# A change to a kernel

A Trainium2 kernel in raw Bass. Each change is traced through the code before it is run; then its result is given, and at the end why.

## The inputs

From the reference program:

~~~python
D_MODEL = 1024
BATCH = 1
SEQ = 256
DEPTH = 2
N_META = 16
D_RNN = D_MODEL
LRU_HEADS = 16
LRU_HEAD_DIM = D_RNN // LRU_HEADS
CONV_A = 4
LRU_C = 8.0
D_CONV = D_MODEL
CONV_B = 3
N_GROUPS = 4
EXPERTS_PER_GROUP = 8
N_EXPERTS = N_GROUPS * EXPERTS_PER_GROUP
TOP_K = 2
D_EXPERT = D_MODEL // 2
BLK = 128
N_MIXERS = 2
N_A_LAYERS = (DEPTH + 1) // 2
N_B_LAYERS = DEPTH // 2
ALPHA = (2.0 * DEPTH) ** 0.25
BETA = (8.0 * DEPTH) ** -0.25
LN_EPS = 1e-5
SSM_GROUP = 16
N_GROUPS_2 = D_MODEL // SSM_GROUP
SSM_STATE = 64
DT_MIN = 1e-3
DT_MAX = 1e-1
N_HEADS = 8
QK_NOPE = 128
QK_ROPE = 64
V_HEAD = 128
Q_LORA = 384
KV_LORA = 256
ROPE_THETA = 10000.0
Q_BLOCK = 128
SM_SCALE = (QK_NOPE + QK_ROPE) ** -0.5
NEG_INF = -1e30
D_FF = 4 * D_MODEL
N_A_LAYERS_2 = DEPTH // 2
N_B_LAYERS_2 = DEPTH - N_A_LAYERS_2
DN_ALPHA = (2 * DEPTH) ** 0.25
DN_BETA = (8 * DEPTH) ** -0.25
RMS_EPS = 1e-6
_drawn_inputs = setup_inputs
def setup_inputs(seed=0):
    out = dict(first_inputs(seed))
    for name, value in second_inputs(seed + 1).items():
        if name != "x":
            out[name + "_2"] = value
    return out
def setup_inputs(seed=0):
    import zlib
    import numpy as np
    out = dict(_drawn_inputs(seed))
    spreads = {}
    factors = {'lru_conv_b': 3.752,
     'lru_b_a': 8.0,
     'lru_b_i': 8.0,
     'moe_b_group': 8.0,
     'moe_b_expert': 7.02,
     'ssm_lam_re_2': 64.0,
     'ssm_lam_im_2': 45.768,
     'ssm_log_dt_2': 46.848,
     'ssm_b_re_2': 63.936,
     'ssm_b_im_2': 64.0,
     'ssm_c_re_2': 64.0,
     'ssm_c_im_2': 64.0,
     'kv_norm_g_2': 8.0,
     'q_norm_g_2': 8.0}
    for name, (base, spread) in spreads.items():
        noise = np.random.default_rng([zlib.crc32(name.encode()), seed]).standard_normal(out[name].shape)
        drawn = base * np.exp(spread * noise) if base else spread * noise
        out[name] = __import__('jax').numpy.asarray(drawn.astype(out[name].dtype))
    for name, factor in factors.items():
        out[name] = (out[name] * factor).astype(out[name].dtype)
    return out
~~~

## The kernel

This version passes the check below. Parts that the changes do not touch are left out, as marked.

~~~python
from contextlib import ExitStack
import math
import numpy as np
import concourse.bass as bass
from concourse import mybir
F32 = mybir.dt.float32
I32 = mybir.dt.int32
U32 = mybir.dt.uint32
ALU = mybir.AluOpType
ACT = mybir.ActivationFunctionType
AX = mybir.AxisListType
P = 128
D = 1024
DC = D // P
NMETA = 16
SEQ = 256
T = NMETA + SEQ
BLOCKS = [(0, NMETA), (NMETA, P), (NMETA + P, P)]
ALPHA = 4.0 ** 0.25
LN_EPS = 1e-5
RMS_EPS = 1e-6
NG, EPG = 4, 8
NE = NG * EPG
DE = D // 2
CAP = 32
ROUND_ROWS = NE * CAP
MAX_ROUNDS = -(-T // CAP)
SLOT = 4096
NSLOT = 6
GROUP = 4
NGRP = NE // GROUP
PREP_AT = {4: 2, 5: 3, 8: 4, 9: 5, 12: 6, 13: 7, 16: 8, 17: 9, 20: 10, 21: 11}
LH, LHD = 16, 64
CONV_A, CONV_B = 4, 3
SG, SC, SS = 64, 16, 64
ST = SG * SS // P
HEADS, NOPE, ROPE, VH = 8, 128, 64, 128
QL, KVL = 384, 256
SM_SCALE = (NOPE + ROPE) ** -0.5
DFF = 4 * D
BIG = 1.0e30
ROUNDER = 1.5 * 2.0 ** 23
TWO_PI = 2.0 * math.pi
PI2_A = 6.28125
PI2_B = float(np.float32(np.round((TWO_PI - PI2_A) * 2.0 ** 21) / 2.0 ** 21))
PI2_C = TWO_PI - PI2_A - PI2_B
PI_IN = 3.1415925
def first_and_second_block(nc, a, out):
    rot_dram = nc.dram_tensor("s5_rotations", [4, P, SLOT], F32).ap()
    ctx = ExitStack()
    with ctx:
# ... lines 52 to 54 left out
        ln_blocks = {"mix0": [0, 1, 2], "ffn0": [1, 2], "mix1": [1, 2], "ffn1": [1, 2],
                     "s5": [1, 2], "mlp0": [1, 2], "mla": [1, 2], "mlp1": [1, 2]}
        ln_order = list(ln_blocks)
        shared, base = {}, {}
        def share(kind, counts):
            total = 0
            for name, n in counts:
                shared[name], base[name] = kind, total
                total += n
        for kind in ("var", "sd", "normed"):
            share(kind, [(f"{n}_{kind}", len(b)) for n, b in ln_blocks.items()])
        for kind in ("turned", "hT"):
            share(kind, [(f"x_{kind}", 6)] + [(f"{n}_{kind}", 2 * len(b)) for n, b in ln_blocks.items()])
        share("mixed", [(f"{n}_mixed", len(b)) for n, b in ln_blocks.items() if not n.startswith("ffn")])
        share("piece", [(f"{n}_piece", 7 if n.startswith("mlp") else 1) for n in ln_blocks if not n.startswith("ffn")])
        for kind in ("gate_up", "silu", "hid_ready", "hid_turned", "hidT_ready", "down", "y_ready", "weights_in_slots",
                     "combined"):
            share(kind, [(f"{kind}{l}", NE) for l in range(2)])
# ... lines 73 to 75 left out
        for kind in ("logits", "choice", "ranks", "totals", "glog", "gexp", "vdiff", "vexp", "choices_ready",
                     "choices_turned", "choices_flat", "choices_spread", "spread_out", "rounds_known"):
            share(kind, [(f"{kind}{l}", 1) for l in range(2)])
        share("masked", [(f"masked{l}", 3 - l) for l in range(2)])
        for kind in ("ff_proj", "ff_relu", "ff_sq"):
            share(kind, [(f"{kind}{l}", DFF // P) for l in range(2)])
# ... lines 82 to 87 left out
        share("evacuated", [("lru_evac", 16), ("sc_cg_out", 8), ("s5_g", 8), ("glu_sig", 8)])
        share("left_ready", [("lru_z", 8), ("sc_z", 8), ("s5_y", 8), ("glu_done", 8), ("oT", 8)])
        share("gated", [("lru_conv", 8), ("sc_gated", 8), ("s5_rotated", ST)])
        share("projected", [("lru_proj", 16), ("sc_cg", 8), ("glu_proj", 8)])
# ... lines 92 to 94 left out
        def S(name):
            name = shared.get(name, name)
            if name not in sems:
                sems[name] = nc.alloc_semaphore(name)
            return sems[name]
        def nth(name, count):
            return S(name), base.get(name, 0) + count
# ... lines 102 to 104 left out
        hT = sb("hT", [P, DC, T])
# ... lines 106 to 110 left out
        before = sb("before", [P, P])
# ... lines 112 to 125 left out
        meta_h = sb("meta_h", [P, DC, NMETA])
# ... lines 127 to 130 left out
        ps = ctx.enter_context(nc.psum_tensor("ps", [P, 8, 512], F32))
# ... lines 132 to 146 left out
        def cols(w, c0, n):
            return w[:, c0:c0 + n].rearrange("(k p) n -> p k n", p=P)
# ... lines 149 to 151 left out
        def add(name, source, over):
            plan.append((name, source, over))
        lw, lo = a["lru_w_in"][0], a["lru_w_out"][0]
        for i, (n, c0) in enumerate((("lru_x0", D), ("lru_x1", D + 512), ("lru_y0", 0), ("lru_y1", 512))):
            add(n, cols(lw, c0, 512), ("lru_proj", 4 * i + 4))
# ... lines 157 to 163 left out
        for hf in range(2):
            for n, c0 in (("cg", D), ("v", 2 * D), ("bg", 0)):
                add(f"sc_{n}{hf}", cols(sw, c0 + 512 * hf, 512), (f"sc_{n}", 4 * hf + 4))
        add_rows("sc_out", so, 2, "mix1", 2)
        add("experts1", None, None)
        for t in range(4):
            add(f"s5_rot{t}", rot_dram[t], ("s5_summed", 8 * t + 8))
        gw, go = a["ssm_w_glu_2"][0], a["ssm_w_out_2"][0]
        for hf in range(2):
            add(f"glu_v{hf}", cols(gw, 512 * hf, 512), ("glu_proj", 4 * hf + 4))
            add(f"glu_g{hf}", cols(gw, D + 512 * hf, 512), ("glu_proj", 4 * hf + 4))
        add_rows("s5_out", go, 2, "s5", 2)
        def add_mlp(layer):
            for j in range(8):
# ... lines 178 to 184 stand in the diff
            add(f"q_b{j}", cols(a["q_w_b_2"][0], 768 * j, 768), ("q_rope", 2))
        add_rows("attn_out", a["attn_w_o_2"][0], 2, "mla", 2)
        add_mlp(1)
        place, turn, at = {}, {}, 0
        expert_at = {}
        turns = [0] * NSLOT
        holder = [None] * NSLOT
        free_when = {}
        for name, _, over in plan:
            if name.startswith("experts"):
                six = [(at + j) % NSLOT for j in range(6)]
# ... lines 196 to 205 left out
                for b in range(2):
                    for kind, s in order[b]:
                        holder[s] = (("down" if kind == "down" else "gate_up") + name[-1], NE - 1 + b)
            else:
                s = at % NSLOT
# ... lines 211 to 213 left out
                at += 1
        def slot_wait(eng, name):
            eng.wait_ge(loaded[place[name]], 16 * (turn[name] + 1))
        def slot_view(name, k, n):
            return ring[:, place[name], 0:k * n].rearrange("p (k n) -> p k n", k=k)
# ... lines 219 to 237 left out
        TC = SEQ + CONV_B - 1
        sc_cg = [region(260 * b, TC) for b in range(2)]
        sc_cv = [region(520 + 260 * b, TC) for b in range(2)]
        sc_a = region(1040, SEQ)
        sc_z = region(1300, DC, SEQ)
        xT = [region(1024 * b, DC, P) for b in range(2)]
        meta_rows = region(1024, 1024)[0:NMETA]
# ... lines 245 to 267 left out
        ff = region(0, DFF // P, SEQ)
# ... lines 269 to 274 left out
        ckv = region(9472, 2, KVL + ROPE)
        cq = region(10112, 2, QL)
        ckvT = region(10880, KVL // P, SEQ)
        cqT = region(11392, QL // P, SEQ)
        cos_t = region(12160, 2, ROPE // 2)
        sin_t = region(12224, 2, ROPE // 2)
        ang = region(12288, 2, ROPE // 2)
        angk = region(12352, 2, ROPE // 2)
        qr_in = region(12416, HEADS, ROPE)
        qr_rot = region(12928, HEADS, ROPE)
# ... lines 285 to 290 left out
        inv_f = region(15168, ROPE // 2)
        g_kv = region(15200, KVL)
        g_q = region(15456, QL)
        qr_rot_b = [qr_rot, qr_in]
        kr2 = region(15840, 2, 2, ROPE)
        block = ctx.enter_context(nc.Block())
        ln_rows = {
            "mix0": (a["ln_g"][0, 0:1], a["ln_b"][0, 0:1]), "ffn0": (a["ln_g"][0, 1:2], a["ln_b"][0, 1:2]),
            "mix1": (a["ln_g"][1, 0:1], a["ln_b"][1, 0:1]), "ffn1": (a["ln_g"][1, 1:2], a["ln_b"][1, 1:2]),
            "s5": (a["ln_mix_g_2"][0:1], a["ln_mix_b_2"][0:1]), "mlp0": (a["ln_ffn_g_2"][0:1], a["ln_ffn_b_2"][0:1]),
# ... lines 301 to 309 left out
        def _(sp):
# ... lines 311 to 313 left out
            def load_experts(l, name):
                order, before_ = expert_at[name]
                w = {"gate": a["moe_w_gate"][l], "up": a["moe_w_up"][l], "down": a["moe_w_down"][l]}
                def load_pair(e, step, first):
                    for b in range(2):
                        for kind, s in order[b]:
                            src = w[kind][e + b]
                            if kind == "down":
                                src = src.rearrange("(q p) n -> p q n", p=P)
                                dst = ring[:, s, :].rearrange("p (q n) -> p q n", q=4)
                            else:
                                src = src.rearrange("(p k) n -> p (k n)", k=DC)
                                dst = ring[:, s, :]
                            if first:
                                slot_free(free_when[name][s])
                            else:
                                sp.wait_ge(*nth(("down" if kind == "down" else "gate_up") + str(l), step * 2 + (b - 1)))
                            sp.dma_start(dst, src).then_inc(loaded[s], 16)
# ... lines 332 to 336 left out
                with sp.If(rounds > 1):
                    sp.wait_ge(*nth(f"down{l}", NE))
                    with sp.Fori(1, rounds) as r:
                        with sp.Fori(0, NE) as e:
                            n = (r - 1) * NE + e
                            sp.wait_ge(*nth(f"more_slots{l}", n + 1))
                            for kind, s in (("gate", 0), ("up", 1), ("down", 2)):
                                src = w[kind][e]
                                if kind == "down":
                                    src = src.rearrange("(q p) n -> p q n", p=P)
                                    dst = ring[:, s, :].rearrange("p (q n) -> p q n", q=4)
                                else:
                                    src = src.rearrange("(p k) n -> p (k n)", k=DC)
                                    dst = ring[:, s, :]
                                sp.dma_start(dst, src).then_inc(S(f"more_loaded{l}"), 16)
# ... lines 352 to 354 left out
            for b, (t0, n) in enumerate(BLOCKS):
                src = a["meta_tokens"] if b == 0 else a["x"][0, t0 - NMETA:t0 - NMETA + n, :]
# ... lines 357 to 364 left out
            for i, w in enumerate((a["lru_w_a"][0], a["lru_w_i"][0])):
# ... lines 366 to 369 left out
            for name, src, _ in plan:
# ... lines 371 to 381 left out
                dst = ring[:, s, 0:n]
                if len(src.shape) == 3:
                    dst = dst.rearrange("p (k n) -> p k n", k=src.shape[1])
                sp.dma_start(dst, src).then_inc(loaded[s], 16)
            for b in (1, 2):
                sp.wait_ge(*nth("mlp1_normed", b))
                t0 = BLOCKS[b][0] - NMETA
                sp.dma_start(out[0, t0:t0 + P, :], hres[:, b, :]).then_inc(S("stored"), 16)
            sp.wait_ge(*nth("stored", 32))
        @block.gpsimd
        def _(pool):
# ... lines 393 to 411 left out
            nc.gpsimd.affine_select(out=first_rows[:, :], in_=ones[:, 0:1], compare_op=ALU.is_gt, fill=0.0,
                                    base=NMETA, pattern=[[0, 1]], channel_multiplier=-1).then_inc(S("consts"), 1)
# ... lines 414 to 420 left out
            def broadcast_rows(n):
                g, b = ln_rows[n]
                i = ln_order.index(n)
                if i > 0:
                    prev = ln_order[i - 1]
                    pool.wait_ge(*nth(f"{prev}_normed", len(ln_blocks[prev])))
                for dst, src in ((gain_bc, g), (bias_bc, b)):
                    pool.dma_start(dst[0:1, :], src).then_inc(S("rows_loaded"), 16)
                pool.wait_ge(*nth("rows_loaded", 32 * (i + 1)))
                for dst in (gain_bc, bias_bc):
                    nc.gpsimd.partition_broadcast(dst, dst[0:1, :], P).then_inc(S("rows_ready"), 1)
            def load_s5():
                for i, src in enumerate((a["ssm_lam_re_2"][0], a["ssm_lam_im_2"][0])):
                    pool.dma_start(pre[0:SG, i, :], src).then_inc(S("s5_loaded"), 16)
                pool.dma_start(pre[0:SG, 2, 0:1], a["ssm_log_dt_2"][0].rearrange("(g o) -> g o", o=1)).then_inc(S("s5_loaded"), 16)
                for dst, src in ((s5_br, a["ssm_b_re_2"][0]), (s5_bi, a["ssm_b_im_2"][0])):
                    pool.dma_start(dst[0:SS, :].rearrange("p (g c) -> p g c", c=SC),
                                   src.rearrange("g p c -> p g c")).then_inc(S("s5_loaded"), 16)
                for i, src in enumerate((a["ssm_c_re_2"][0], a["ssm_c_im_2"][0])):
# ... lines 440 to 445 left out
            broadcast_rows("ffn0")
# ... lines 447 to 453 left out
            def s5_by_sine(s):
                b = s % 2
                name = f"s5_rot{s // 8}"
                if s % 8 == 0:
                    slot_wait(pool, name)
# ... lines 459 to 473 left out
            broadcast_rows("mlp0")
# ... lines 475 to 478 left out
            pool.wait_ge(*nth("mlp0_normed", 2))
            for dst, src, n in ((inv_f, a["inv_freq"], ROPE // 2), (g_kv, a["kv_norm_g_2"], KVL), (g_q, a["q_norm_g_2"][0], QL)):
                pool.dma_start(dst[0:1, :], src.rearrange("(o n) -> o n", o=1)).then_inc(S("attn_rows"), 16)
            pool.wait_ge(*nth("attn_rows", 48))
            for dst in (inv_f, g_kv, g_q):
                nc.gpsimd.partition_broadcast(dst, dst[0:1, :], P).then_inc(S("attn_bc"), 1)
            broadcast_rows("mlp1")
        @block.tensor
        def _(pe):
            def transposes(n, blocks, hold, only=None, bank=0):
                for i, b in enumerate(blocks):
                    if only is not None and i != only:
                        continue
                    m = BLOCKS[b][1]
                    pe.wait_ge(*nth(hold, i + 1)) if hold else pe.wait_ge(*nth(f"x_loaded{b}", 16))
                    for h in range(2):
                        j = 2 * i + h
                        if j >= 2:
                            pe.wait_ge(*nth(f"{n}_hT", j - 1))
                        for c in range(4):
                            mm = pe.transpose(ps[:, bank + j % 2, c * P:c * P + m], hres[0:m, b, (4 * h + c) * P:(4 * h + c + 1) * P],
                                              ident[0:m, 0:m])
                        mm.then_inc(S(f"{n}_turned"), 1)
            def project(name, c, bank, t0, n, sem_):
                w = slot_view(name, DC, 512)
                for k in range(DC):
# ... lines 505 to 510 stand in the diff
                    m = BLOCKS[b][1]
                    t0 = BLOCKS[b][0] - t_off
                    w = slot_view(pieces[p_], 4, D)
                    for k in range(4):
                        kk = 4 * p_ + k
                        for hf in range(2):
                            mm = pe.matmul(ps[0:m, 2 + 2 * b + hf, :], left[:, kk, t0:t0 + m],
                                           w[:, k, 512 * hf:512 * hf + 512], start=(kk == 0), stop=(kk == 4 * last + 3))
                    return mm
                for p_ in range(last - 1):
                    slot_wait(pe, pieces[p_])
# ... lines 522 to 524 left out
                for b in blocks:
                    slot_wait(pe, pieces[last - 1])
# ... lines 527 to 529 left out
                    slot_wait(pe, pieces[last])
                    piece(last, b).then_inc(S(f"{n}_mixed"), 1)
            def gate_up(x, bank, g):
                gu = ring[:, g:g + 2, :].rearrange("p u (k n) -> p k u n", k=DC)
                for k in range(DC):
                    for q in range(4):
                        mm = pe.matmul(ps[32 * q:32 * q + 32, bank, 0:256].rearrange("p (u n) -> p u n", u=2),
                                       x[:, k, :], gu[:, k, :, P * q:P * q + P], start=(k == 0), stop=(k == DC - 1))
                return mm
            def down(hT_, bank, s):
                w = ring[:, s, :].rearrange("p (k n) -> p k n", k=4)
                for k in range(4):
                    for q in range(4):
                        mm = pe.matmul(ps[32 * q:32 * q + 32, bank, 0:256], hT_[:, 32 * k:32 * k + 32],
                                       w[:, k, 256 * q:256 * q + 256], start=(k == 0), stop=(k == 3))
                return mm
            def dispatch(blocks, k0, n, bank, width):
                for k in range(k0, k0 + n):
                    for i, b in enumerate(blocks):
                        m = BLOCKS[b][1]
                        mm = pe.matmul(ps[:, bank, width * (k - k0):width * (k - k0) + width], hres[0:m, b, P * k:P * k + P],
                                       one_hot[0:m, i, 0:width], start=(i == 0), stop=(i == len(blocks) - 1), skip_group_check=True)
                return mm
            def combine(l, w, y, wm, first):
                for b in (1, 2):
                    t0 = BLOCKS[b][0] - (0 if l == 0 else NMETA)
                    for q in range(4):
                        r = slice(32 * q, 32 * q + 32)
                        mm = pe.matmul(ps[:, q, SEQ * (b - 1):SEQ * b], w[r, t0:t0 + P], y[r, :],
# ... lines 559 to 583 left out
            def moe(l):
                blocks = moe_blocks[l]
                nb = len(blocks)
                def logits(i):
                    b = blocks[i]
                    t0, m = BLOCKS[b]
                    out_ = ps[0:m, 7, 36 * i:36 * i + 36]
                    for k in range(DC):
                        pe.matmul(out_, hT[:, k, t0:t0 + m], w_route[:, l, k, :], start=(k == 0 and b == 1), stop=False,
# ... lines 593 to 598 left out
                for i in range(nb):
                    transposes(f"mix{l}", blocks, f"mix{l}_normed", only=i)
                    if blocks[i] == 2:
                        pe.wait_ge(*nth(f"mix{l}_hT", 2 * i))
# ... lines 603 to 605 left out
                pe.wait_ge(*nth(f"mix{l}_hT", 2 * nb))
# ... lines 607 to 622 left out
                for i, b in enumerate(blocks):
                    m = BLOCKS[b][1]
                    at = BLOCKS[b][0] - (0 if l == 0 else NMETA)
                    mm = pe.transpose(ps[0:4, 4, at:at + m], choices[0:m, i, :], ident[0:m, 0:m])
# ... lines 627 to 637 left out
                for e in range(NE):
# ... lines 639 to 668 left out
                    if l == 0 and e == 0:
                        pe.wait_ge(*nth("meta_rows", 1))
                        for c in range(DC):
                            mm = pe.transpose(ps[:, 6, NMETA * c:NMETA * c + NMETA], meta_rows[:, P * c:P * c + P], ident[0:NMETA, 0:NMETA])
# ... lines 673 to 712 left out
            for j in range(16):
# ... lines 714 to 716 left out
                if j % 4 == 0:
                    slot_wait(pe, name)
                project(name, j % 4, 2 + j % 4, 0, T, "lru_proj")
                if j == 1:
                    pe.wait_ge(*nth("gates_loaded", 64))
                    pe.wait_ge(*nth("par_ready", 1))
                if 2 <= j < 10:
                    lru_gates(j - 2)
            pe.wait_ge(*nth("lru_evac", 16))
            pe.wait_ge(*nth("lru_sig", DC))
            pe.wait_ge(*nth("lru_z", DC))
            rows_out("mix0", [0, 1, 2], ["lru_out0", "lru_out1"], lru_y, 0)
            moe(0)
            for name in ("meta_sum", "meta_square"):
# ... lines 731 to 743 stand in the diff
                    if m >= 2:
                        pe.wait_ge(*nth("sc_z", m - 1))
                    bank = 2 + 3 * (m % 2) + i
                    t0, n = (t_first, TC) if kind != "bg" else (NMETA, SEQ)
                    project(name, m % 4, bank, t0, n, f"sc_{kind}")
            pe.wait_ge(*nth("sc_z", DC))
            rows_out("mix1", [1, 2], ["sc_out0", "sc_out1"], sc_z, NMETA)
            moe(1)
            transposes("ffn1", [1, 2], "ffn1_normed", bank=6)
            pe.wait_ge(*nth("ffn1_hT", 4))
            pe.wait_ge(*nth("maps_ready", 1))
            mp = maps
            def s5_in(s0):
                for s in (s0, s0 + 1):
                    if s >= 4:
                        pe.wait_ge(*nth("s5_rotated", s - 3))
                for i in range(2):
                    for s in (s0, s0 + 1):
                        m, j = s // 4, s % 4
                        r = slice(32 * j, 32 * j + 32)
                        mm = pe.matmul(ps[:, s % 4, SEQ * i:SEQ * i + SEQ], mp[r, i, m, :], hT[r, m, NMETA:T],
# ... lines 765 to 791 left out
            for m in range(DC):
                for i, kind in enumerate("vg"):
                    name = f"glu_{kind}{m // 4}"
                    if m % 4 == 0:
                        slot_wait(pe, name)
                    if m >= 2:
                        pe.wait_ge(*nth("glu_done", m - 1))
                    w = slot_view(name, DC, 512)
                    for k in range(DC):
                        mm = pe.matmul(ps[:, 2 * (m % 2) + i, 0:SEQ], w[:, k, P * (m % 4):P * (m % 4) + P], s5_g[:, k, :],
                                       start=(k == 0), stop=(k == DC - 1))
# ... lines 803 to 812 stand in the diff
                    if c >= 4:
                        pe.wait_ge(*nth(f"ff_relu{layer}", c - 3))
                    project(name, c % 4, 2 + c % 4, NMETA, SEQ, f"ff_proj{layer}")
# ... lines 816 to 827 stand in the diff
                    mm.then_inc(S("latent"), 1)
            pe.wait_ge(*nth("kv_normed", 2))
            for k in range(KVL // P):
                for b in range(2):
                    mm = pe.transpose(ps[:, 0, 256 * k + P * b:256 * k + P * b + P], ckv[:, b, P * k:P * k + P], ident[:, :])
            mm.then_inc(S("ckv_turned"), 1)
            pe.wait_ge(*nth("q_normed", 2))
            for k in range(2):
                for b in range(2):
                    mm = pe.transpose(ps[:, 1, 256 * k + P * b:256 * k + P * b + P], cq[:, b, P * k:P * k + P], ident[:, :])
            for b in range(2):
                mm = pe.transpose(ps[:, 6, P * b:P * b + P], cq[:, b, 2 * P:3 * P], ident[:, :])
            mm.then_inc(S("cq_turned"), 1)
            pe.wait_ge(*nth("ckvT", 1))
            slot_wait(pe, "kv_b")
            wkv = slot_view("kv_b", 2, HEADS * (NOPE + VH)).rearrange("p k (h n) -> p k h n", h=HEADS)
# ... lines 844 to 850 left out
            for b in range(2):
                for hh in range(2):
                    bank = (7, 0, 1, 6)[2 * b + hh]
                    for k in range(2):
                        mm = pe.matmul(ps[:, bank, :].rearrange("p (h n) -> p h n", h=4), ckvT[:, k, P * b:P * b + P],
                                       wkv[:, k, 4 * hh:4 * hh + 4, NOPE:NOPE + VH], start=(k == 0), stop=(k == 1))
                    mm.then_inc(S("values"), 1)
            for h in range(HEADS):
                name = f"q_b{h // 4}"
                if h % 4 == 0:
                    slot_wait(pe, name)
                w = slot_view(name, 3, 768).rearrange("p k (h n) -> p k h n", h=4)
# ... lines 863 to 869 left out
            for b in range(2):
                bank = (7, 0)[b]
                pe.wait_ge(*nth("values_out", b + 1))
                for hh in range(2):
                    w = slot_view(f"q_b{hh}", 3, 768).rearrange("p k (h n) -> p k h n", h=4)
                    for k in range(3):
                        mm = pe.matmul(ps[:, bank, 256 * hh:256 * hh + 256].rearrange("p (h n) -> p h n", h=4),
                                       cqT[:, k, P * b:P * b + P], w[:, k, :, NOPE:NOPE + ROPE],
# ... lines 878 to 927 left out
            rows_out("mla", [1, 2], ["attn_out0", "attn_out1"], oT, NMETA)
            mlp(1, "mla")
        @block.scalar
        def _(act):
# ... lines 932 to 937 left out
            def evac_turned(n, blocks, bank=0, only=None):
                for i, b in enumerate(blocks):
                    if only is not None and i != only:
                        continue
                    t0, m = BLOCKS[b]
                    for h in range(2):
                        j = 2 * i + h
                        act.wait_ge(*nth(f"{n}_turned", j + 1))
                        A(hT[:, 4 * h:4 * h + 4, t0:t0 + m], ps[:, bank + j % 2, :].rearrange("p (c n) -> p c n", c=4)[:, :, 0:m],
                          ACT.Copy).then_inc(S(f"{n}_hT"), 1)
            def deviations(n, only=None):
                for i, b in enumerate(ln_blocks[n]):
                    if only is not None and i != only:
                        continue
                    m = BLOCKS[b][1]
                    act.wait_ge(*nth(f"{n}_var", i + 1))
                    A(mean_var[0:m, i, 2:3], mean_var[0:m, i, 1:2], ACT.Sqrt, bias=eps_t[0:m, 0:1]).then_inc(S(f"{n}_sd"), 1)
# ... lines 955 to 966 left out
            def moe(l):
# ... lines 968 to 970 left out
                deviations(f"mix{l}")
                evac_turned(f"mix{l}", blocks)
# ... lines 973 to 977 left out
                for h in range(2):
                    act.wait_ge(*nth(f"dispatched{l}", h + 1))
                    A(xT[0][:, 4 * h:4 * h + 4, :], ps[:, 6 - h, :].rearrange("p (k s) -> p k s", k=4), ACT.Copy)\
                        .then_inc(S(f"xT_ready{l}"), 1)
                act.wait_ge(*nth(f"choices_turned{l}", 1))
                A(flat[:, 0:nt], ps[0:4, 4, 0:nt], ACT.Copy).then_inc(S(f"choices_flat{l}"), 1)
                act.wait_ge(*nth(f"choices_spread{l}", 1))
                A(spread[:, :, 0:nt], ps[:, 0:4, 0:nt], ACT.Copy).then_inc(S(f"spread_out{l}"), 1)
                for e in range(NE):
# ... lines 987 to 990 left out
                    A(hidT[b], ps[:, 4 + b, 256:256 + P], ACT.Copy).then_inc(S(f"hidT_ready{l}"), 1)
                    if j >= 2 and g + 1 < NGRP:
                        h = j - 2
                        act.wait_ge(*nth(f"dispatched{l}", 2 * g + 3 + h))
                        A(xT[(g + 1) % 2][:, 4 * h:4 * h + 4, :], ps[:, 6, :].rearrange("p (k s) -> p k s", k=4), ACT.Copy)\
                            .then_inc(S(f"xT_ready{l}"), 1)
                    if l == 0 and e == 0:
                        act.wait_ge(*nth("meta_turned", 1))
                        A(meta_h[:, :, :], ps[:, 6, 0:DC * NMETA].rearrange("p (c t) -> p c t", c=DC), ACT.Copy).then_inc(S("meta_out"), 1)
# ... lines 1000 to 1002 left out
                with act.If(rounds > 1):
                    with act.Fori(1, rounds) as r:
                        with act.Fori(0, NE) as e:
                            n = (r - 1) * NE + e
                            act.wait_ge(*nth(f"more_dispatched{l}", n + 1))
                            A(xT[0][:, :, 0:CAP], ps[:, 6, 0:DC * CAP].rearrange("p (k s) -> p k s", k=DC), ACT.Copy)\
# ... lines 1009 to 1012 left out
                            A(hidT[0], ps[:, 4, 256:256 + P], ACT.Copy).then_inc(S(f"more_hidT{l}"), 1)
                act.end_ifs()
                deviations(f"ffn{l}", only=0)
                if l == 0:
                    act.wait_ge(*nth("meta_squared", 1))
                    A(meta_acc[:, 2, :], ps[:, 5, 0:NMETA], ACT.Sqrt, scale=1.0 / D, bias=eps_t[:, 0:1]).then_inc(S("meta_sd"), 1)
                evac_turned(f"ffn{l}", blocks[-2:], bank=6, only=0)
                deviations(f"ffn{l}", only=1)
                evac_turned(f"ffn{l}", blocks[-2:], bank=6, only=1)
            evac_turned("x", [0, 1, 2])
# ... lines 1023 to 1030 left out
            for j in range(DC):
                act.wait_ge(*nth("lru_proj", j + 1))
                A(lru_x[:, j, PAD_A:PAD_A + T], ps[:, 2 + j % 4, 0:T], ACT.Copy).then_inc(S("lru_evac"), 1)
# ... lines 1034 to 1037 left out
            for j in range(DC, 2 * DC):
                act.wait_ge(*nth("lru_proj", j + 1))
                A(lru_y[:, j - DC, :], ps[:, 2 + j % 4, 0:T], ACT.Copy).then_inc(S("lru_evac"), 1)
# ... lines 1041 to 1048 left out
                    A(lru_y[:, c, :], lru_y[:, c, :], ACT.Gelu_apprx_tanh).then_inc(S("lru_gelu"), 1)
            moe(0)
            def rotations(g):
                b = g % 2
                act.wait_ge(*nth("rot_turns", g + 1))
                A(rot[b][:, :, 0, :], rot[b][:, :, 1, :], ACT.Abs).then_inc(S("rot_abs"), 1)
                act.wait_ge(*nth("rot_abs", g + 1))
                A(rot[b][:, :, 0, :], rot[b][:, :, 0, :], ACT.Sin, scale=-2 * PI_IN, bias=eps_t[:, 1:2]).then_inc(S("rot_ready"), 1)
                A(rot[b][:, :, 1, :], rot[b][:, :, 1, :], ACT.Sin, scale=2 * PI_IN).then_inc(S("rot_ready"), 1)
            for m in range(DC):
                act.wait_ge(*nth("sc_cg", m + 1))
                if m >= 2:
                    act.wait_ge(*nth("sc_gated", m - 1))
                A(sc_cg[m % 2], ps[:, 2 + 3 * (m % 2), 0:TC], ACT.Copy).then_inc(S("sc_cg_out"), 1)
                if m >= 1:
                    rotations(m - 1)
            rotations(DC - 1)
            moe(1)
            act.wait_ge(*nth("maps_ready", 1))
            act.wait_ge(*nth("ffn1_normed", 2))
            A(s5_ncre, maps[:, 2], ACT.Copy, scale=-1.0).then_inc(S("s5_ncre"), 1)
            for m in range(DC):
                act.wait_ge(*nth("s5_y", m + 1))
                A(s5_g[:, m, :], s5_y[:, m, :], ACT.Gelu_apprx_tanh).then_inc(S("s5_g"), 1)
            for m in range(DC):
                act.wait_ge(*nth("glu_proj", m + 1))
                if m >= 2:
# ... lines 1076 to 1101 stand in the diff
            act.wait_ge(*nth("ckv_turned", 1))
            A(ckvT, ps[:, 0, :].rearrange("p (k n) -> p k n", k=2), ACT.Copy).then_inc(S("ckvT"), 1)
            act.wait_ge(*nth("cq_turned", 1))
            A(cqT[:, 0:2, :], ps[:, 1, :].rearrange("p (k n) -> p k n", k=2), ACT.Copy).then_inc(S("cqT_a"), 1)
            A(cqT[:, 2, :], ps[:, 6, 0:256], ACT.Copy).then_inc(S("cqT_a"), 1)
            act.wait_ge(*nth("cqT_a", 2))
            act.sem_inc(S("cqT"), 1)
            for j in range(4):
                act.wait_ge(*nth("keys", j + 1))
                A(knT[:, 2 * j:2 * j + 2, :], ps[:, 2 + j, :].rearrange("p (h n) -> p h n", h=2), ACT.Copy).then_inc(S("keys_out"), 1)
            for j in range(4):
                act.wait_ge(*nth("queries", j + 1))
                A(qnT[:, 2 * j:2 * j + 2, :], ps[:, 2 + j, :].rearrange("p (h n) -> p h n", h=2), ACT.Copy).then_inc(S("queries_out"), 1)
            for b in range(2):
                act.wait_ge(*nth("qr_turned", b + 1))
                A(qrT[:, :, P * b:P * b + P], ps[:, (1, 6)[b], :].rearrange("p (g n) -> p g n", g=4), ACT.Copy)\
                    .then_inc(S("queries_out"), 1)
            act.wait_ge(*nth("kr_turned", 1))
            A(krT, ps[:, 7, 0:SEQ], ACT.Copy).then_inc(S("queries_out"), 1)
            act.wait_ge(*nth("queries_out", 7))
            act.sem_inc(S("attn_left"), 1)
            for u in range(2 * HEADS + 3):
# ... lines 1124 to 1128 left out
                if u >= 3:
                    v = u - 3
                    act.wait_ge(*nth("prob_turned", v + 1))
                    A(probT[v % 2][:, 0:v % 2 + 1, :], ps[:, 4 + v % 2, 0:P * (v % 2 + 1)].rearrange("p (c n) -> p c n", n=P),
                      ACT.Copy).then_inc(S("probT"), 1)
            mlp(1, "mla")
            deviations("mlp1")
        @block.vector
        def _(dve):
# ... lines 1138 to 1149 left out
            def normalised(n, i, b, write):
# ... lines 1151 to 1159 left out
                src, dst, bias = write(x, hres[0:m, b, :], bias_bc[0:m, :])
                V.scalar_tensor_tensor(out=dst, in0=src, scalar=mean_var[0:m, i, 3:4], in1=bias, op0=ALU.mult, op1=ALU.add)\
                    .then_inc(S(f"{n}_normed"), 1)
            def plain(x, dst, bias):
                return x, dst, bias
            def to_packed(x, dst, bias):
                return packed(x), two(dst, P), packed(bias)
            def mix_norm(n, write=plain):
                blocks = ln_blocks[n]
                for i, b in enumerate(blocks):
# ... lines 1170 to 1187 left out
            def slot_weights(l, e):
                nt = T if l == 0 else SEQ
                w, u, at = weights_t[e % 2][:, 0:nt], weights_u[:, 0:nt], slot_ids[:, e:e + 1]
                if e >= 2:
                    dve.wait_ge(*nth(f"combined{l}", e - 1))
                V.scalar_tensor_tensor(out=w, in0=spread[:, 0, 0:nt], scalar=at, in1=spread[:, 2, 0:nt], op0=ALU.is_equal, op1=ALU.mult)
                link(V.scalar_tensor_tensor(out=u, in0=spread[:, 1, 0:nt], scalar=at, in1=spread[:, 3, 0:nt],
                                            op0=ALU.is_equal, op1=ALU.mult))
                ins = V.tensor_tensor(w, w, u, ALU.add)
                if l == 0:
                    link(ins)
                    ins = V.tensor_tensor(meta_w[e % 2], w[:, 0:NMETA].unsqueeze(1).to_broadcast([P, 4, NMETA]),
                                          quarter[:, 0:4].unsqueeze(2).to_broadcast([P, 4, NMETA]), ALU.mult)
                ins.then_inc(S(f"weights_in_slots{l}"), 1)
            def route(l):
                nb = len(moe_blocks[l])
                rt, rb = tmp_a[:, :], rowb[:, :]
                def v3(t, at, w):
                    return t[:, at:at + nb * w].rearrange("p (b w) -> p b w", b=nb)
# ... lines 1207 to 1222 left out
                def first_index(values, top, w, scratch, dst):
                    link(V.tensor_tensor(scratch, values, wide(top, w), ALU.is_lt))
                    link(V.scalar_tensor_tensor(out=scratch, in0=scratch, scalar=BIG, in1=iot(w), op0=ALU.mult, op1=ALU.add))
                    link(V.tensor_reduce(dst, scratch, AX.X, ALU.min))
# ... lines 1227 to 1264 left out
                for k, (o, ix, rk) in enumerate(((o1, i1, rk1), (o2, i2, rk2))):
# ... lines 1266 to 1390 left out
            def moe(l):
# ... lines 1392 to 1396 left out
                for e in range(NE):
# ... lines 1398 to 1406 left out
                    if l == 0 and e == 0:
                        V.tensor_copy(two(meta_rows, DC), unpacked(hres[0:NMETA, 0, :])).then_inc(S("meta_rows"), 1)
# ... lines 1409 to 1411 left out
                with dve.If(rounds > 1):
                    nb, nt = len(blocks), T if l == 0 else SEQ
                    w, u, at = weights_t[0][:, 0:nt], weights_u[:, 0:nt], slot_ids[:, NE:NE + 1]
                    dve.wait_ge(*nth(f"combined{l}", NE))
                    V.tensor_scalar(slots_left[:, 0:nb, :], slots_left[:, 0:nb, :], float(-P), None, ALU.add)
                    V.tensor_scalar(at, slot_ids[:, 0:1], float(ROUND_ROWS), None, ALU.add).then_inc(S(f"more_at{l}"), 1)
                    with dve.Fori(1, rounds) as r:
                        with dve.Fori(0, NE) as e:
# ... lines 1420 to 1429 left out
                            V.scalar_tensor_tensor(out=w, in0=spread[:, 0, 0:nt], scalar=at, in1=spread[:, 2, 0:nt],
                                                   op0=ALU.is_equal, op1=ALU.mult)
                            V.scalar_tensor_tensor(out=u, in0=spread[:, 1, 0:nt], scalar=at, in1=spread[:, 3, 0:nt],
# ... lines 1433 to 1435 left out
                            if l == 0:
                                dve.wait_ge(*nth("more_weights0", n + 1))
                                V.tensor_tensor(meta_w[0], w[:, 0:NMETA].unsqueeze(1).to_broadcast([P, 4, NMETA]),
                                                quarter[:, 0:4].unsqueeze(2).to_broadcast([P, 4, NMETA]), ALU.mult)
# ... lines 1440 to 1444 left out
                            V.tensor_scalar(at, at, float(CAP), None, ALU.add).then_inc(S(f"more_at{l}"), 1)
# ... lines 1446 to 1456 left out
                for i, b in enumerate((1, 2)):
# ... lines 1458 to 1465 left out
                    if l == 0 and i == 0:
                        wide16 = lambda t: t.unsqueeze(1).to_broadcast([P, DC, NMETA])
                        dve.wait_ge(*nth("meta_summed", 1))
                        link(V.tensor_scalar(meta_acc[:, 3, :], ps[:, 4, 0:NMETA], 1.0 / D, None, ALU.mult))
# ... lines 1470 to 1473 left out
                    if l == 0 and i == 0:
# ... lines 1475 to 1477 left out
                        link(V.tensor_tensor(meta_d, meta_d, par[:, :, 12].unsqueeze(2).to_broadcast([P, DC, NMETA]), ALU.mult))
                        V.tensor_tensor(hT[:, :, 0:NMETA], meta_d, par[:, :, 13].unsqueeze(2).to_broadcast([P, DC, NMETA]), ALU.add)\
                            .then_inc(S("meta_normed"), 1)
# ... lines 1481 to 1553 left out
                for j in range(4):
                    ins = V.scalar_tensor_tensor(out=f[:, j], in0=iota_t, scalar=phase[:, 1, 4 * g + j:4 * g + j + 1],
                                                 in1=rot_k[:, j, :], op0=ALU.mult, op1=ALU.subtract)
                link(ins)
                for j in range(4):
                    ins = V.scalar_tensor_tensor(out=f[:, j], in0=iota_t, scalar=phase[:, 2, 4 * g + j:4 * g + j + 1],
                                                 in1=f[:, j], op0=ALU.mult, op1=ALU.add)
                link(ins)
                V.tensor_scalar(f, f, 0.5, -0.5, ALU.min, ALU.max).then_inc(S("rot_turns"), 1)
            for m in range(DC):
                b = m % 2
                dve.wait_ge(*nth("sc_cg_out", m + 1))
                dve.wait_ge(*nth("sc_v", m + 1))
                V.tensor_tensor(sc_cv[b], sc_cg[b], ps[:, 3 + 3 * b, 0:TC], ALU.mult).then_inc(S("sc_gated"), 1)
                dve.wait_ge(*nth("sc_gated", m + 1))
                link(V.tensor_scalar(sc_a, sc_cv[b][:, 0:SEQ], par[:, m, 8:9], None, ALU.mult))
                for k in range(1, CONV_B):
                    link(V.scalar_tensor_tensor(out=sc_a, in0=sc_cv[b][:, k:k + SEQ], scalar=par[:, m, 8 + k:9 + k], in1=sc_a,
                                                op0=ALU.mult, op1=ALU.add))
                dve.wait_ge(*nth("sc_bg", m + 1))
                V.tensor_tensor(sc_z[:, m, :], sc_a, ps[:, 4 + 3 * b, 0:SEQ], ALU.mult).then_inc(S("sc_z"), 1)
                prep_turns(m)
            moe(1)
            def s5_rotate(s):
                b = s % 2
                name = f"s5_rot{s // 8}"
                if s % 8 == 0:
                    slot_wait(dve, name)
                dve.wait_ge(*nth("s5_bu", s + 1))
                if s >= 2:
                    dve.wait_ge(*nth("s5_v", s - 1))
                cs = ring[:, place[name], 512 * (s % 8):512 * (s % 8) + 512].rearrange("p (i n) -> p i n", i=2)
                bu = ps[:, s % 4, :].rearrange("p (i n) -> p i n", i=2)
                V.tensor_tensor(s5_p1[b], bu, cs[:, 0:1, :].to_broadcast([P, 2, SEQ]), ALU.mult)
# ... lines 1588 to 1602 left out
            def s5_skip(m):
                dve.wait_ge(*nth("s5_summed", 4 * m + 4))
                V.scalar_tensor_tensor(out=s5_y[:, m, :], in0=hT[:, m, NMETA:T], scalar=par[:, m, 11:12],
# ... lines 1606 to 1618 left out
            def mlp(layer):
                for c in range(DFF // P):
                    dve.wait_ge(*nth(f"ff_relu{layer}", c + 1))
                    V.tensor_tensor(ff[:, c, :], ff[:, c, :], ff[:, c, :], ALU.mult).then_inc(S(f"ff_sq{layer}"), 1)
                mix_norm(f"mlp{layer}")
# ... lines 1624 to 1634 left out
            def rotate(x, dst, nh, b):
                h = ROPE // 2
# ... lines 1637 to 1640 left out
                link(V.tensor_tensor(u[1], x[:, :, h:ROPE], s, ALU.mult))
                link(V.tensor_tensor(dst[:, :, 0:h], u[0], u[1], ALU.subtract))
                V.tensor_tensor(u[0], x[:, :, 0:h], s, ALU.mult)
                link(V.tensor_tensor(u[1], x[:, :, h:ROPE], c, ALU.mult))
                return V.tensor_tensor(dst[:, :, h:ROPE], u[0], u[1], ALU.add)
# ... lines 1646 to 1648 left out
            for i, (x, n, g, sem_) in enumerate(((ckv, KVL, g_kv, "kv_normed"), (cq, QL, g_q, "q_normed"))):
# ... lines 1650 to 1653 left out
            for b in range(2):
                link(rotate(ckv[:, b:b + 1, KVL:KVL + ROPE], kr2[:, b, 0:1, :], 1, b))
# ... lines 1656 to 1698 left out
def kernel(**inputs):
# ... lines 1700 to 1705 left out
    for name, value in inputs.items():
        v = _np.ascontiguousarray(value)
        arrays[f"in_{name}"] = v
        args[name] = nc.dram_tensor(f"in_{name}", v.shape, _mybir.dt.from_np(v.dtype), kind="ExternalInput").ap()
    freq = _np.array([10000.0 ** (-i / 32) for i in range(32)], _np.float32)
    arrays["const_inv_freq"] = freq
    args["inv_freq"] = nc.dram_tensor("const_inv_freq", freq.shape, F32, kind="ExternalInput").ap()
    out = nc.dram_tensor("out_0", (1, SEQ, D), F32, kind="ExternalOutput").ap()
# ... lines 1714 to 1716 left out
~~~

## The check

Each version is built for the chip and then run in the instruction-level simulator with its race detector on. The run must end, and the outputs must be finite and agree with the reference within bounds. A version can fail by a data race, a semaphore race, a deadlock, NaN or inf, wrong values, a read of memory that it has not written, or a refusal by the build. The simulator fills memory that was never written with NaN and refuses most reads of bytes that still belong to an earlier tile. The race detector takes semaphore waits and drains, with what follows from them, as order. Queue order serves between TensorE's matmuls and transposes, except in the row-tile case below; on another engine it does not order a compute instruction's write after an earlier compute instruction's read, whatever the distance. It also counts as data races, when nothing orders them, two engines on one PSUM bank and 32-partition quadrant, reads included; two matmuls from different row tiles of one tiling mode into one bank and quadrant; and two Pool instructions in which different Q7 cores both read or both write the same 16 partitions, the cores being counted from each operand's start partition. A wait on an engine's compute instruction covers its earlier compute instructions. Most reads of SBUF or PSUM bytes last written under another tensor's name are refused, padding included.

## Change 1, to the kernel above

~~~diff
--- before.py
+++ after.py
@@ -178,7 +178,7 @@
                 add(f"ff1_{layer}_{j}", cols(a["w_ff1_2"][layer], 512 * j, 512), (f"ff_proj{layer}", 4 * j + 4))
             add_rows(f"ff2_{layer}_", a["w_ff2_2"][layer], 8, f"mlp{layer}", 2)
         add_mlp(0)
-        add("kv_a", cols(a["kv_w_a_2"], 0, KVL + ROPE), ("latent", 2))
+        add("kv_a", cols(a["kv_w_a_2"], 0, KVL + ROPE), ("latent", 3))
         add("q_a", cols(a["q_w_a_2"][0], 0, QL), ("latent", 4))
         add("kv_b", rows(a["kv_w_b_2"], 0, KVL), ("values", 4))
         for j in range(2):
@@ -505,6 +505,12 @@
                     mm = pe.matmul(ps[:, bank, 0:n], w[:, k, P * c:P * c + P], hT[:, k, t0:t0 + n],
                                    start=(k == 0), stop=(k == DC - 1))
                 mm.then_inc(S(sem_), 1)
+            def project_part(name, c, bank, at, t0, n):
+                w = slot_view(name, DC, 512)
+                for k in range(DC):
+                    mm = pe.matmul(ps[:, bank, at:at + n], w[:, k, P * c:P * c + P], hT[:, k, t0:t0 + n],
+                                   start=(k == 0), stop=(k == DC - 1))
+                return mm
             def rows_out(n, blocks, pieces, left, t_off):
                 last = len(pieces) - 1
                 def piece(p_, b):
@@ -731,13 +737,24 @@
                 pe.wait_ge(*nth(name, 1))
                 pe.matmul(ps[:, 4 if name == "meta_sum" else 5, 0:NMETA], ones[:, :], meta_acc[:, 0 if name == "meta_sum" else 1, :],
                           start=True, stop=True).then_inc(S("meta_summed" if name == "meta_sum" else "meta_squared"), 1)
-            transposes("ffn0", [1, 2], "ffn0_normed", bank=6)
-            pe.wait_ge(*nth("ffn0_hT", 4))
-            pe.wait_ge(*nth("meta_normed", 1))
             t_first = NMETA - (CONV_B - 1)
-            for m in range(DC):
+            def sc_first(i):
+                transposes("ffn0", [1, 2], "ffn0_normed", bank=6, only=i)
+                pe.wait_ge(*nth("ffn0_hT", 2 * i + 2))
+                if i == 0:
+                    pe.wait_ge(*nth("meta_normed", 1))
+                for c, kind in enumerate(("cg", "v", "bg")):
+                    slot_wait(pe, f"sc_{kind}0")
+                    t0 = NMETA if kind == "bg" else t_first
+                    end = NMETA + P
+                    if i == 0:
+                        project_part(f"sc_{kind}0", 0, 2 + c, 0, t0, end - t0)
+                    else:
+                        project_part(f"sc_{kind}0", 0, 2 + c, end - t0, end, P).then_inc(S(f"sc_{kind}"), 1)
+            for i in range(2):
+                sc_first(i)
+            for m in range(1, DC):
                 for i, kind in enumerate(("cg", "v", "bg")):
-                    j = 3 * m + i
                     name = f"sc_{kind}{m // 4}"
                     if m % 4 == 0:
                         slot_wait(pe, name)
@@ -803,10 +820,19 @@
                 mm.then_inc(S("glu_proj"), 1)
             pe.wait_ge(*nth("glu_done", DC))
             rows_out("s5", [1, 2], ["s5_out0", "s5_out1"], s5_y, NMETA)
+            def ff_first(layer, before_):
+                name = f"ff1_{layer}_0"
+                for i in range(2):
+                    transposes(before_, [1, 2], f"{before_}_normed", only=i)
+                    slot_wait(pe, name)
+                    pe.wait_ge(*nth(f"{before_}_hT", 2 * i + 2))
+                    for c in range(4):
+                        mm = project_part(name, c, 2 + c, P * i, NMETA + P * i, P)
+                        if i == 1:
+                            mm.then_inc(S(f"ff_proj{layer}"), 1)
             def mlp(layer, before_):
-                transposes(before_, [1, 2], f"{before_}_normed")
-                pe.wait_ge(*nth(f"{before_}_hT", 4))
-                for c in range(DFF // P):
+                ff_first(layer, before_)
+                for c in range(4, DFF // P):
                     name = f"ff1_{layer}_{c // 4}"
                     if c % 4 == 0:
                         slot_wait(pe, name)
@@ -816,12 +842,12 @@
                 pe.wait_ge(*nth(f"ff_sq{layer}", DFF // P))
                 rows_out(f"mlp{layer}", [1, 2], [f"ff2_{layer}_{j}" for j in range(8)], ff, NMETA)
             mlp(0, "s5")
-            transposes("mlp0", [1, 2], "mlp0_normed")
-            pe.wait_ge(*nth("mlp0_hT", 4))
-            for name, n, bank in (("kv_a", KVL + ROPE, 2), ("q_a", QL, 4)):
-                slot_wait(pe, name)
-                w = slot_view(name, DC, n)
-                for b in range(2):
+            for b in range(2):
+                transposes("mlp0", [1, 2], "mlp0_normed", only=b)
+                pe.wait_ge(*nth("mlp0_hT", 2 * b + 2))
+                for name, n, bank in (("kv_a", KVL + ROPE, 2), ("q_a", QL, 4)):
+                    slot_wait(pe, name)
+                    w = slot_view(name, DC, n)
                     for k in range(DC):
                         mm = pe.matmul(ps[:, bank + b, 0:n], hT[:, k, NMETA + P * b:NMETA + P * b + P], w[:, k, :],
                                        start=(k == 0), stop=(k == DC - 1))
@@ -1076,26 +1102,28 @@
                     act.wait_ge(*nth("glu_done", m - 1))
                 A(s5_sig[m % 2], ps[:, 2 * (m % 2) + 1, 0:SEQ], ACT.Sigmoid).then_inc(S("glu_sig"), 1)
             def mlp(layer, before_):
-                deviations(before_)
-                evac_turned(before_, [1, 2])
+                for i in range(2):
+                    deviations(before_, only=i)
+                    evac_turned(before_, [1, 2], only=i)
                 for c in range(DFF // P):
                     act.wait_ge(*nth(f"ff_proj{layer}", c + 1))
                     A(ff[:, c, :], ps[:, 2 + c % 4, 0:SEQ], ACT.Relu).then_inc(S(f"ff_relu{layer}"), 1)
             mlp(0, "s5")
-            deviations("mlp0")
-            evac_turned("mlp0", [1, 2])
+            for i in range(2):
+                deviations("mlp0", only=i)
+                evac_turned("mlp0", [1, 2], only=i)
             act.wait_ge(*nth("angles", 1))
             A(sin_t, ang, ACT.Sin).then_inc(S("a_tab"), 1)
             A(angk, ang, ACT.Abs).then_inc(S("a_tab"), 1)
             act.wait_ge(*nth("a_tab", 2))
             A(cos_t, angk, ACT.Sin, scale=-1.0, bias=eps_t[:, 1:2]).then_inc(S("a_tab"), 1)
-            for i, (bank, n, full, dst) in enumerate(((2, KVL, KVL + ROPE, ckv), (4, QL, QL, cq))):
-                for b in range(2):
-                    act.wait_ge(*nth("latent", 2 * i + b + 1))
+            for b in range(2):
+                for i, (bank, n, full, dst) in enumerate(((2, KVL, KVL + ROPE, ckv), (4, QL, QL, cq))):
+                    act.wait_ge(*nth("latent", 2 * b + i + 1))
                     A(dst[:, b, :], ps[:, bank + b, 0:full], ACT.Copy).then_inc(S("latent_out"), 1)
                     A(rope_u[:, 0:n], ps[:, bank + b, 0:n], ACT.Square, accum_out=sq_sum[:, 2 * i + b:2 * i + b + 1])\
                         .then_inc(S("latent_sq"), 1)
-                    act.wait_ge(*nth("latent_sq", 2 * i + b + 1))
+                    act.wait_ge(*nth("latent_sq", 2 * b + i + 1))
             for i, n in enumerate((KVL, QL)):
                 A(sq_sum[:, 4 + 2 * i:6 + 2 * i], sq_sum[:, 2 * i:2 * i + 2], ACT.Sqrt, scale=1.0 / n, bias=eps_t[:, 2:3])\
                     .then_inc(S("latent_rms"), 1)
~~~

### Trace

1. Hunks in order.
- `kv_a` becomes free at `latent` 3 instead of 2.
- `project_part` is new: it writes columns `at:at+n` of one bank and returns the last matmul.
- `sc_first` splits m=0 of the short convolution by token block. It touches banks 2, 3, 4 and `sc_cg`, `sc_v`, `sc_bg`. The main loop starts at 1.
- `ff_first` splits c=0..3 of each MLP by block, in banks 2 to 5.
- The PE latent loop puts b outside, in banks 2/3 and 4/5.
- ACT interleaves `deviations` and `evac_turned` per block, and reads the latents in the new order.

2. Do the `kv_a` and `q_a` releases match? PE now increments `latent` for kv b0 (1), q b0 (2), kv b1 (3), q b1 (4). The last use of `kv_a` is the third and of `q_a` the fourth. The constants 3 and 4 agree, and the slots are not overwritten early.

3. Widths in `sc_first`. For cg and v, `t_first` = 16-2 = 14 and `end` = 144, so part 0 is 130 columns at 0, reading hT 14:144. Part 1 is 128 columns at 130, reading hT 144:272. The total is 258 = TC. For bg, t0 = 16: 128 at 0, then 128 at 128, total 256. Each output stays within 512 columns of one bank.

4. Does `start=True` of part 1 spoil part 0? The Trainium skill's PSUM page says that first_mm clears bits over the bank and leaves the data. Part 0 has already had its eight k steps, and nothing accumulates onto it again. Its values stay. The same holds for `ff_first`, where columns 0:128 are complete before 128:256 begin.

5. Counts in `sc_first`. Only i=1 increments, once per kind, so `sc_cg`, `sc_v` and `sc_bg` each reach 1 for m=0. m=1 brings 2, and m=7 brings 8. The plan's `4 * hf + 4` and the consumers' `m + 1` still match. At m=1 the banks are 5, 6, 7. Banks 6 and 7 held the ffn0 transposes, whose evacuation is covered by `ffn0_hT` 4 in `sc_first(1)`. At m=2 the wait `sc_z` 1 protects banks 2, 3, 4.

6. hT readiness in `sc_first(0)`. Block 1's columns come with `ffn0_hT` 2, and the meta columns 14 and 15 with `meta_normed` 1. Both are waited on. Part 1 waits for `ffn0_hT` 4. The slots are waited on as well.

7. Meta banks. The sums are in bank 4 (read by DVE) and bank 5 (read by ACT into `meta_sd`). Bank 4 is rewritten by bg after `meta_normed`, whose computation uses the DVE read of `ps[:, 4, 0:NMETA]`. That write is closed by `meta_normed`.

8. What else lives in banks 2 and 3 when `sc_first(0)` writes them? `combine` writes `ps[:, q, SEQ * (b - 1):SEQ * b]` for q = 0..3. Block 1's result is in columns 0:256 of banks 0 to 3, and block 2's in columns 256:512 of the same four banks. DVE must read block 2's half to form the residual of the second ffn0 block.

Before the change, PE reached banks 2 and 3 only after both transposes, hence after `ffn0_normed` 2 and `ffn0_hT` 4. That chain ordered every combined read before the projection. Now cg writes bank 2 and v writes bank 3 after `ffn0_normed` 1, `ffn0_hT` 2 and `meta_normed` 1.

9. Do these three waits cover DVE's read for block 2? The DVE loop is `for i, b in enumerate((1, 2))`, and `meta_normed` is incremented under `if l == 0 and i == 0`, inside the first trip. Anything DVE does in the i=1 trip comes after that increment. ACT matches this shape: `deviations(f"ffn{l}", only=0)`, the evacuation of block 1, then `deviations(..., only=1)`. The `bank=6` of the ffn transposes also keeps block 1's transposes off banks 0 and 1.

The lines of the residual read (within 1446 to 1465) are left out. They could read both halves before the first normalisation, which would close the hazard. The printed per-block structure points instead to a read in trip i=1, where no printed wait orders it before the PE writes.

10. Does the column difference help? PE writes 0:130 and DVE reads 256:512, so the bytes are disjoint. The Trainium skill's PSUM page says that two engines on one bank and quadrant collide whatever the address. All 128 partitions are used, so all quadrants of banks 2 and 3 are shared. The check counts that as a data race.

11. `ff_first` against the preceding row outputs. `rows_out` writes `2 + 2 * b + hf`: block 1 in banks 4, 5 and block 2 in 6, 7. Part i=0 writes banks 2 to 5 after normed 1, so DVE is done with 4 and 5. Block 2's banks 6 and 7 are untouched, and the transposes use 0 and 1. Here the split avoids the clash found in step 9. Increments occur only at i=1, c=0..3, giving 1 to 4. c=4 waits for `ff_relu` 1, then reuses bank 2; the last, c=31, waits for 28.

12. Latents. b=0 writes banks 2 and 4 after `mlp0_normed` 1; b=1 writes 3 and 5 after normed 2. Block 2's row output is in 6 and 7. ACT reads `bank + b` with waits 2b+i+1 = 1, 2, 3, 4, matching step 2. `rope_u` is rewritten only after `latent_sq` 2b+i+1. `sq_sum` columns are still 2i+b, and the roots come after all four. DVE's waits in lines 1646 to 1653 are left out; a wait on the roots would cover the copies.

13. ACT interleave: deviation 0, evacuation 0 (needs normed 1), deviation 1. DVE needs sd 1 for normed 1, and `mix_norm` between is left out. A cycle arises only if it asks for sd 2 before normed 1, which nothing printed suggests. Evacuations keep turned 1, 2, 3, 4, and PE's `j - 1` waits still resolve.

14. Weighing. Counts, widths and releases hold. The riskiest access is the projection of m=0, block 1, into banks 2 and 3 while block 2's combined rows are still there for DVE. The waits on `ffn0_normed` 1 and `meta_normed` 1 reach only DVE's first trip. The forecast is a data race by PSUM bank conflict, with the unseen residual lines as the remaining doubt.

Verdict before the run: it fails with a data race (chance of passing: 14 in 100).

### Result

The version failed with a data race.

~~~text
PsumBankConflict: PSUM bank conflict (core 0): PE WRITE(ps) and the earlier DVE READ(ps) both use PSUM bank 2, partitions 0-31, and nothing orders them: the earlier instruction is DVE instruction #579 and engine PE is only synchronized with DVE instructions through #576.
Prior Instruction I-10286 : DVE TensorScalarPtr out=[dt.float32@multi_set+2560:[[3072, 128], [1, 256]]] in=[dt.float32@hres_set+2112:[[3072, 128], [1, 32], [128, 8]], 1.4142135623730951, dt.float32@ps_set+1280:[[4096, 128], [1, 256]]] op0=AluOpType.mult reverse0=False op1=AluOpType.add reverse1=False apply_transpose=False is_tensor_scalar_addr=False is_scalar_tensor_tensor=True is_tensor_tensor_scan=False negate_second_output=False 
Current Instruction I-3718 :  PE Matmult wait:S[slot0_loaded]>=288 out=[dt.float32@ps_set+1024:[[4096, 128], [1, 130]]] in=[dt.float32@hT_set+14:[[2176, 128], [1, 130]], dt.float32@ring_set:[[24576, 128], [1, 128]]] start_tensor_calc=True stop_tensor_calc=False tile_size=(128, 128) tile_position=(0, 0) 
~~~

## Trying a fix

Steps 8 to 10 found it: DVE #579 reads block 2's half of bank 2 at `ps_set+1280`, while the PE write at `ps_set+1024`, 130 wide, is ordered only through #576. Parts in banks 2 and 3 must follow `ffn0_normed` 2; bank 4's `bg` part may stay early.

~~~diff
--- before.py
+++ after.py
@@ -739,17 +739,24 @@
                           start=True, stop=True).then_inc(S("meta_summed" if name == "meta_sum" else "meta_squared"), 1)
             t_first = NMETA - (CONV_B - 1)
+            def sc_part(kind, i):
+                slot_wait(pe, f"sc_{kind}0")
+                bank = 2 + ("cg", "v", "bg").index(kind)
+                t0 = NMETA if kind == "bg" else t_first
+                end = NMETA + P
+                if i == 0:
+                    return project_part(f"sc_{kind}0", 0, bank, 0, t0, end - t0)
+                return project_part(f"sc_{kind}0", 0, bank, end - t0, end, P)
             def sc_first(i):
                 transposes("ffn0", [1, 2], "ffn0_normed", bank=6, only=i)
+                if i == 1:
+                    for kind in ("cg", "v"):
+                        sc_part(kind, 0)
                 pe.wait_ge(*nth("ffn0_hT", 2 * i + 2))
                 if i == 0:
                     pe.wait_ge(*nth("meta_normed", 1))
-                for c, kind in enumerate(("cg", "v", "bg")):
-                    slot_wait(pe, f"sc_{kind}0")
-                    t0 = NMETA if kind == "bg" else t_first
-                    end = NMETA + P
-                    if i == 0:
-                        project_part(f"sc_{kind}0", 0, 2 + c, 0, t0, end - t0)
-                    else:
-                        project_part(f"sc_{kind}0", 0, 2 + c, end - t0, end, P).then_inc(S(f"sc_{kind}"), 1)
+                    sc_part("bg", 0)
+                else:
+                    for kind in ("cg", "v", "bg"):
+                        sc_part(kind, 1).then_inc(S(f"sc_{kind}"), 1)
             for i in range(2):
                 sc_first(i)
~~~

The second `transposes` call waits for `ffn0_normed` 2, which follows DVE's residual reads, so the `cg` and `v` parts now come after them. They still precede the wait for `ffn0_hT` 4. Increments, widths and consumer banks are unchanged, and `bg` keeps bank 4 behind `meta_normed`. The new order needs no extra semaphore. The remaining risk is a hidden fault in the reordered latents, whose DVE waits are left out, or in `ff_first`. Chance of passing: 79 in 100.

The patched version passed the check.

The run confirms that the race is gone in the simulator; the patched version was not run on a chip. The patch cures the fault: `cg` and `v` enter banks 2 and 3 after the second `transposes` call. "must follow `ffn0_normed` 2" is too strong: they must follow DVE's read, and `ffn0_var` 2 would also show that. Given up is the overlap of their first parts with block 2's normalisation; `bg` keeps it.

## Why change 1 failed

The deciding rule is in the message, and the Trainium skill's PSUM page agrees: two engines on one bank and quadrant collide even at disjoint columns. Before the change PE waited for `ffn0_hT` 4, which follows `ffn0_normed` 2 and so the residual reads of both blocks. A chip would be harmed whenever the two overlap, with an error status and mostly wrong data for the reader; not run there.

The trace in hindsight. Steps 8 to 10 decided it.

Steps 8 and 9 inferred the residual read from the loop shape, its lines being left out; the message settles that doubt. It names bank 2 alone, so the same clash in bank 3 is likely, not shown. Steps 12 and 13 also rested on left-out lines; the patched version keeps those edits and passes, which closes them for the simulator.

To carry over. When a change lets a PSUM write start behind an earlier wait than before, check its bank for accesses by other engines that the later wait used to cover, by bank and quadrant and not by column, and find the wait that now orders each of them.
